# A change to a kernel

A Trainium2 kernel in Tile. Each change is traced through the code before it is run; then its result is given, and at the end why.

## The inputs

From the reference program:

~~~python
D_MODEL = 1024
BATCH = 1
SEQ = 256
DEPTH = 2
BLOCK = 128
HEAD_DIM = 64
N_HEADS_FOX = 16
N_HEADS_DIL = 16
WIDTH_FOX = N_HEADS_FOX * HEAD_DIM
WIDTH_DIL = N_HEADS_DIL * HEAD_DIM
DIL_PATTERNS = ((128, 1), (512, 4), (2048, 16))
N_HEADS_RET = 4
RET_QK_DIM = 256
RET_V_DIM = 512
RET_CHUNK = 128
ROT_BASE = 10000.0
EPS = 1e-6
NEG = -1e30
N_EVEN = (DEPTH + 1) // 2
N_ODD = DEPTH // 2
EVEN_IN = 4 * WIDTH_FOX + N_HEADS_FOX + 4 * WIDTH_DIL
EVEN_MIX = WIDTH_FOX + WIDTH_DIL
ODD_IN = 2 * N_HEADS_RET * RET_QK_DIM + 2 * N_HEADS_RET * RET_V_DIM
ODD_MIX = N_HEADS_RET * RET_V_DIM
f32 = jnp.float32
N_HEADS = 8
N_KV = 2
HPG = N_HEADS // N_KV
ATTN_W = N_HEADS * HEAD_DIM
KV_W = N_KV * HEAD_DIM
CONV_CH = D_MODEL - ATTN_W
CONV_W = 3
D_MIX = ATTN_W + CONV_CH
CMP_BLOCK = 32
CMP_STRIDE = 16
CMP_HIDDEN = 256
SEL_BLOCK = 64
SEL_TOPN = 16
WINDOW = 512
WIN_QBLOCK = 128
SEL_QCHUNK = 64
D_FF = 2816
N_EXPERTS = 8
TOP_K = 2
D_FF_EXPERT = 1408
N_DENSE = (DEPTH + 1) // 2
def setup_inputs(seed=0):
    out = dict(first_inputs(seed))
    for name, value in second_inputs(seed + 1).items():
        if name != "x":
            out[name + "_2"] = value
    return out
def setup_inputs(seed=0):
    import zlib
    import numpy as np
    out = dict(_drawn_inputs(seed))
    spreads = {}
    factors = {'even_norm': 4.29, 'cmp_pos_2': 4.638, 'cmp_b1_2': 8.0, 'cmp_b2_2': 8.0, 'odd_norm': 8.0}
    for name, (base, spread) in spreads.items():
        noise = np.random.default_rng([zlib.crc32(name.encode()), seed]).standard_normal(out[name].shape)
        drawn = base * np.exp(spread * noise) if base else spread * noise
        out[name] = jnp.asarray(drawn.astype(out[name].dtype))
    for name, factor in factors.items():
        out[name] = (out[name] * factor).astype(out[name].dtype)
    return out
~~~

## The kernel

This version passes the check below. Parts that the changes do not touch are left out, as marked.

~~~python
# ... lines 1 to 4 stand in the diff
import concourse.tile as tile
from concourse import mybir
F32 = mybir.dt.float32
F32R = mybir.dt.float32r
BF = mybir.dt.bfloat16
I32 = mybir.dt.int32
AF = mybir.ActivationFunctionType
ALU = mybir.AluOpType
AX = mybir.AxisListType.X
S, D = 256, 1024
# ... lines 15 to 17 left out
class Weights:
    def __init__(self, tc, pools, src):
# ... lines 20 to 23 left out
        self.pieces, self.after = 2, None
# ... lines 25 to 31 left out
    def split(self, upto):
        while self.split_to < min(upto, len(self.src)):
# ... lines 34 to 38 left out
            for c in range(0, w, n):
                d = slice(c, min(c + n, w))
                self.nc.scalar.activation(hi[:, d], t[:, d], AF.Copy)
                with self.tc.issue_after(self.after.ins) if self.after else nullcontext():
# ... lines 43 to 46 left out
    def ahead(self):
        self.split(self.used + 1 + AHEAD)
    def next(self, ahead=True):
        if ahead:
            self.ahead()
        self.split(self.used + 1)
        p = self.parts.pop(self.used)
        self.used += 1
        return p
class Side:
    def __init__(self):
        self.queue, self.active = [], []
        self.every, self.count, self.ticks, self.delay = 1, 0, 0, 1
    def add(self, gen):
        self.queue.append([gen, self.ticks + self.delay])
    def run(self, it):
        it[1] += 1
        it[2] = next(it[0], "end")
        if it[2] == "end":
# ... lines 66 to 70 left out
    def pump(self):
        self.count += 1
        if self.count % self.every == 0:
            self.advance()
    def advance(self):
# ... lines 76 to 79 left out
        if self.queue and self.ticks > self.queue[0][1] and (not self.active or self.active[-1][1] >= 3):
            self.active.append([self.queue.pop(0)[0], 0, None])
# ... lines 82 to 86 left out
class Stack:
    def __init__(self, nc, tc, ctx, a, out, order, dbg=None):
        self.nc, self.tc, self.a, self.out, self.dbg = nc, tc, a, out, dbg or {}
        self.const = ctx.enter_context(tc.tile_pool(name="const", bufs=1))
        self.wpools = [ctx.enter_context(tc.tile_pool(name=n, bufs=b))
                       for n, b in (("w_raw", RAW), ("w_hi", HILO), ("w_lo", HILO))]
        full, half = iter(range(a["wts"].shape[0])), iter(range(a["wth"].shape[0]))
        self.src = [a["wts"][next(full)] if w == 2048 else a["wth"][next(half)] for w in order]
        self.W = Weights(tc, self.wpools, self.src)
        self.ps = ctx.enter_context(tc.tile_pool(name="ps", bufs=7, space=bass.MemoryType.PSUM))
        self.o = ctx.enter_context(tc.tile_pool(name="po", bufs=1, space=bass.MemoryType.PSUM))
        self.sm = ctx.enter_context(tc.tile_pool(name="sm", bufs=3))
        self.side = Side()
        self.pend, self.late, self.update = [], None, []
    def bank(self, shape):
        return self.ps.tile(shape, F32, name="ps")
    def small(self, w, name, dt=F32):
        return self.sm.tile([128, w], dt, name=name)
    def spare(self):
        return self.wpools[0].tile([128, 2048], F32, name="w_raw")[:].rearrange("p (t d) -> p t d", t=2)
    def rows(self, *aps, queue=None):
        t = self.spare()
        for i, ap in enumerate(aps):
            if ap is None:
                continue
            (queue or self.nc.gpsimd).dma_start(t[:, i, :], bass.AP(tensor=ap.tensor, offset=ap.offset,
                                                                  ap=[[0, 128], [1, D]]))
        return [t[:, i, :] for i in range(len(aps))]
    def shift(self, i):
        v = self.nc.vector
        f, t = self.sm.tile([24, 128], F32, name="dr", bufs=1), self.sm.tile([24, 128], BF, name="sh_t", bufs=1)
        for j in range(3):
            self.nc.gpsimd.dma_start(f[8 * j:8 * j + 8], self.a["shifts"][i])
        for j in range(2):
            v.tensor_copy(t[:], f[:])
            v.scalar_tensor_tensor(f[:], t[:], self.pick[:, 8 + j:9 + j], f[:], op0=ALU.mult, op1=ALU.add)
        v.tensor_copy(t[:], f[:])
        return t
    def mm3(self, out, l, r, start, stop):
        t = self.nc.tensor
        t.matmul(out, l[0], r[0], start=start, stop=False, skip_group_check=True)
        t.matmul(out, l[0], r[1], start=False, stop=False, skip_group_check=True)
# ... lines 129 to 137 stand in the diff
        ps = self.bank([128, 2, S])
        for c in range(chunks):
            for k in range(8):
                self.mm3(ps[:, c, :], [t[:, k, c * 128:(c + 1) * 128] for t in w],
                         [t[:, k, :] for t in self.xT], k == 0, k == 7)
            self.side.pump()
        self.pend.append(lambda: done(ps))
    def token_units(self, *dones):
        self.evac()
        ps, ws = [], []
        for tt in range(2):
            for i in range(len(dones)):
                if tt == 0:
                    ws.append([t[:].rearrange("p (k c) -> p k c", k=8) for t in self.W.next(not self.late)])
                    ps.append(self.bank([128, 2, S]))
                for k in range(8):
                    self.mm3(ps[i][:, tt, :], [t[:, k, tt * 128:(tt + 1) * 128] for t in self.xT],
                             [t[:, k, :] for t in ws[i]], k == 0, k == 7)
                self.side.pump()
# ... lines 157 to 172 stand in the diff
            acc = [[self.bank([128, 512]) for _ in range(2)] for _ in range(2)]
        pairs = [chunks[i:i + 2] for i in range(0, len(chunks), 2)]
        view = lambda ts: [t[:].rearrange("p (k c) -> p k c", k=2) for t in ts]
        def mm(tt, n, w, k, c, stop):
            self.mm3(acc[tt][n][:], [t[:, tt * 128:(tt + 1) * 128] for t in parts(c)],
                     [t[:, k, n * 512:(n + 1) * 512] for t in w], first and c == chunks[0], stop)
        for pair in pairs[:-last] if done else pairs:
            self.evac()
            w = view(self.W.next())
            for tt in range(2):
# ... lines 183 to 185 left out
                self.side.pump()
        if done:
            self.evac()
            ws = [view(self.W.next(False)) for _ in pairs[-last:]]
            units = list(zip(ws, pairs[-last:]))
            for tt in range(2):
# ... lines 192 to 199 left out
                if tt == 0:
                    self.W.after = done(0, acc[0])
                    self.W.split(self.W.used + 2)
            self.late = lambda: done(1, acc[1])
        return acc
    def rsqrt(self, var, mul, eps):
        v = self.nc.vector
        x, y, t = self.small(1, "rs_x"), self.small(1, "rs_y"), self.small(1, "rs_t")
        v.tensor_scalar(x[:], var, 0.5 * mul, 0.5 * eps, op0=ALU.mult, op1=ALU.add)
        yi = y[:].bitcast(I32)
        v.tensor_single_scalar(yi, x[:].bitcast(I32), 1, op=ALU.logical_shift_right)
        v.tensor_scalar(yi, yi, -1, 0x5f3759df - (1 << 22) - (1 << 31), op0=ALU.mult, op1=ALU.add)
        for _ in range(3):
# ... lines 213 to 215 left out
    def halves(self):
        return [slice(0, 512), slice(512, 1024)]
    def add_to_x(self, tt, acc, factor):
        for n, d in enumerate(self.halves()):
# ... lines 220 to 222 left out
            else:
                self.nc.vector.scalar_tensor_tensor(xs, xs, factor, acc[n][:], op0=ALU.mult, op1=ALU.add)
    def rms(self, tt, g, out):
        xs = self.x[:, tt, :]
        ss = self.small(1, "ss")
        self.nc.scalar.activation(out, xs, AF.Square, accum_out=ss[:])
        for d in self.halves():
            self.nc.vector.tensor_mul(out[:, d], xs[:, d], g[:, d])
        return self.transpose(tt, out, self.rsqrt(ss[:], 1.0 / D, 1e-6))
    def layer_norm(self, tt, g, b, bT=None, acc=None, rms=None):
        v = self.nc.vector
        xs = self.x[:, tt, :]
        st = self.sm.tile([128, 2, 6], F32, name="ln_st")
        for n, d in enumerate(self.halves()):
            if acc is not None:
                v.scalar_tensor_tensor(xs[:, d], xs[:, d], ALPHA, acc[n][:], op0=ALU.mult, op1=ALU.add)
# ... lines 239 to 241 left out
        mv = self.small(2, "ln_mv")
# ... lines 243 to 250 left out
        def update():
# ... lines 252 to 257 left out
    def transpose(self, tt, src, r, shift=None):
# ... lines 259 to 261 left out
        for n in range(2):
# ... lines 263 to 270 left out
            ins = self.split_into(self.xT[0][:, 4 * n:4 * n + 4, t], self.xT[1][:, 4 * n:4 * n + 4, t], ps[:])
        return ins
    def split_into(self, hi, lo, src, scale=1.0):
        self.acted = self.nc.scalar.activation(hi, src, AF.Copy, scale=scale)
        if scale == 1.0:
            return self.nc.vector.tensor_sub(lo, src, hi.bitcast(F32))
        return self.nc.vector.scalar_tensor_tensor(lo, src, scale, hi.bitcast(F32), op0=ALU.mult, op1=ALU.subtract)
    def dump(self, name, now=False):
        if self.late and not now:
            self.todump = name
        elif name in self.dbg:
            self.nc.gpsimd.dma_start(self.dbg[name].rearrange("(t p) d -> p t d", p=128), self.x[:])
# ... lines 283 to 296 left out
    def softmax(self, P, S1, S0, gate=None):
        v, s = self.nc.vector, self.nc.scalar
        mx, rs = self.small(4, "sm_mx"), self.small(4, "sm_rs")
# ... lines 300 to 338 left out
        for tt in range(2):
# ... lines 340 to 352 left out
        for tt in range(2):
# ... lines 354 to 356 left out
    def even(self):
        nc, a, tc = self.nc, self.a, self.tc
        with ExitStack() as ctx:
# ... lines 360 to 371 left out
            io = ctx.enter_context(tc.tile_pool(name="l0io", bufs=2))
# ... lines 373 to 408 left out
                def f(S1, S0, i):
                    if i:
                        nc.tensor.matmul(S1[:], ones[:], cr[:], start=False, stop=False, skip_group_check=True)
                    else:
                        nc.tensor.matmul(S0[:], ones[:], cr[:, :, 0:128], start=False, stop=False,
                                         skip_group_check=True)
                    self.causal(S1, S0, i)
# ... lines 416 to 430 left out
            def g_done(i, ps):
                th = io.tile([128, 2, S], F32, name="th", bufs=1)
# ... lines 433 to 436 left out
            def attend(i, ch):
                q, kz = pairs.pop(i)
                S1, S0 = self.scores(q, kz, fox(i) if ch < 8 else dil)
                yield "pre"
                P1, P0 = self.softmax(P, S1, S0)
                yield
                PT = self.transpose_p(P, P1, P0)
                yield
                o = self.o.tile([128, S], F32, name="o")
                vt = vs[ch // 2][:].rearrange("p t (c h d) -> p t c h d", c=2, h=2)[:, :, ch % 2]
                self.pv(o, PT, vt[:, 0], vt[:, 1], True, True)
                yt = P.tile([128, S], F32, name="y", bufs=1)
                nc.vector.scalar_tensor_tensor(yt[:], o[:], 0.5, gs[ch // 2][:, ch % 2, :], op0=ALU.mult, op1=ALU.mult)
                self.split_into(y[0][:, ch, :], y[1][:, ch, :], yt[:])
# ... lines 451 to 465 left out
            self.side.drain()
# ... lines 467 to 471 left out
    def odd(self):
        nc, a, tc, v = self.nc, self.a, self.tc, self.nc.vector
        with ExitStack() as ctx:
# ... lines 475 to 480 left out
            io = ctx.enter_context(tc.tile_pool(name="l1io", bufs=1))
# ... lines 482 to 496 left out
            def g_done(h, c, ps):
                if c == 0:
                    gs[h] = io.tile([128, 2, 512], F32, name="gs", bufs=2)
                th = io.tile([128, 2, S], F32, name="rt")
# ... lines 501 to 504 left out
            def retain(h, q, k, vv):
# ... lines 506 to 515 left out
                Ap = [io.tile([128, 3, 128], F32R, name=f"A{j}") for j in range(2)]
                self.split_into(Ap[0][:], Ap[1][:], A[:])
                yield
                o = [self.bank([128, 512]) for _ in range(2)]
                for tt, b, sb, first, last in ((0, 0, 0, True, True), (1, 1, 0, True, False), (1, 2, 1, False, True)):
                    self.mm3(o[tt][:], [t[:, b, :] for t in Ap], [t[:, sb, :] for t in vv], first, last)
                yield
                yn = io.tile([128, 2, 512], F32, name="yn")
                for tt in range(2):
                    st6, mv, mr = self.small(6, "gn_st"), self.small(2, "gn_mv"), self.small(1, "gn_mr")
# ... lines 526 to 530 left out
                while h not in ready:
                    yield
                for tt in range(2):
                    v.scalar_tensor_tensor(yn[:, tt, :], yn[:, tt, :], 0.5, gs[h][:, tt, :], op0=ALU.mult, op1=ALU.mult)
                    ps = self.bank([128, 4, 128])
# ... lines 536 to 538 left out
                    self.split_into(y[0][:, 4 * h:4 * h + 4, d], y[1][:, 4 * h:4 * h + 4, d], ps[:])
                    yield
            for h in range(4):
# ... lines 542 to 544 left out
                for key in ("q", "k"):
                    self.feature_unit(lambda ps, key=key: rot_done(key, ps))
                self.evac()
                self.side.add(retain(h, qk["q"], qk["k"], vs[0]))
# ... lines 549 to 556 left out
            self.side.drain()
            def done(tt, acc):
                self.add_to_x(tt, acc, 1.0)
                ms = self.small(1, "ms")
                nc.scalar.activation(sq, self.x[:, tt, :], AF.Square, accum_out=ms[:])
                v.tensor_scalar(ms[:], ms[:], 1.0 / D, 1e-6, op0=ALU.mult, op1=ALU.add)
                return self.layer_norm(tt, gi, bi, bT, rms=(gf, ms[:]))
            self.out_units(list(range(8, 16)), part, acc, done)
        self.dump("d2")
    def mixer(self, l):
        nc, a, tc, v, s = self.nc, self.a, self.tc, self.nc.vector, self.nc.scalar
        with ExitStack() as ctx:
            big = ctx.enter_context(tc.tile_pool(name="mx", bufs=1))
            cv = ctx.enter_context(tc.tile_pool(name="conv", bufs=1))
            P = ctx.enter_context(tc.tile_pool(name="mxp", bufs=2))
# ... lines 572 to 582 left out
                for t in ks:
                    nc.gpsimd.memset(t[64:128, 0, :].bitcast(F32), 0.0)
                    nc.gpsimd.memset(t[0:64, 1, :].bitcast(F32), 0.0)
            def q_done(j, ps):
                self.split_into(q[0][:, 2 * j:2 * j + 2, :], q[1][:, 2 * j:2 * j + 2, :], ps[:], 0.125)
# ... lines 588 to 593 stand in the diff
                        nc.tensor.transpose(pt[:, i, tt * 128:(tt + 1) * 128], t[:, tt, i * 128:(i + 1) * 128], self.ident)
                q_done(j, pt)
            def k_done(ps):
                for i, n in enumerate(("s", "w")):
                    for g in range(2):
                        r = slice(64 * g, 64 * g + 64)
                        self.split_into(kz[n][0][r, g, :], kz[n][1][r, g, :], ps[r, i, :])
            def v_done(ps):
                s.activation(vv[:], ps[:], AF.Copy)
# ... lines 603 to 612 stand in the diff
                vt = vv[:, :, o0:o0 + 128].rearrange("p t (g d) -> p t g d", g=2)
                c0 = 16 if kind == "w" else 8
                gate = [gt[:, tt, c0:c0 + 8].rearrange("p (g h) -> p g h", g=2)[:, :, p] for tt in range(2)]
                S1, S0 = self.scores([t[:, p, :] for t in q], kz[kind], self.causal)
                yield "pre"
                P1, P0 = self.softmax(P, S1, S0, gate)
                yield
                PT = self.transpose_p(P, P1, P0)
                yield
                if kind == "s":
                    outs[p] = self.o.tile([128, S], F32, name="o")
                self.pv(outs[p], PT, vt[:, 0], vt[:, 1], kind == "s", kind == "w")
                if kind == "w":
                    v.tensor_copy(osum[:, p, :], outs[p][:])
            zs = {}
            def uc_done(c, ps):
                u = cv.tile([128, S], F32, name="u")
                s.activation(u[:], ps[:, 0, :], AF.Copy)
                zs[c] = cv.tile([128, S + 2], F32, name="z", bufs=2)
                nc.gpsimd.memset(zs[c][:, 0:2], 0.0)
                v.tensor_mul(zs[c][:, 2:S + 2], u[:], ps[:, 1, :])
            def bg_done(j, ps):
                for i in range(2):
                    c = 2 * j + i
                    t = cv.tile([128, S], F32, name="t")
                    z = zs[c]
                    v.tensor_scalar(t[:], z[:, 2:S + 2], wc[:, c, 2:3], None, op0=ALU.mult)
                    v.scalar_tensor_tensor(t[:], z[:, 1:S + 1], wc[:, c, 1:2], t[:], op0=ALU.mult, op1=ALU.add)
                    v.scalar_tensor_tensor(t[:], z[:, 0:S], wc[:, c, 0:1], t[:], op0=ALU.mult, op1=ALU.add)
                    v.tensor_mul(t[:], t[:], ps[:, i, :])
                    self.split_into(yc[0][:, c, :], yc[1][:, c, :], t[:])
            with tc.tile_pool(name="cmp", bufs=1) as cp:
# ... lines 645 to 662 left out
                def c_done(ps):
                    for c in range(2):
# ... lines 665 to 674 left out
                        for h in range(2):
                            for g in range(2):
                                v.tensor_add(wf[:, 8 * h:8 * h + 8, g, :],
                                             wb[:, g, h:h + 15, :].rearrange("p m b -> p b m"),
                                             pos[:, c, 8 * h:8 * h + 8, None].to_broadcast([128, 8, 15]))
                        self.split_into(win[c][0][:, 0:480], win[c][1][:, 0:480],
                                        wf[:].rearrange("p j g n -> p (j g n)"))
                hid = [cp.tile([32, 2, 256], F32, name=f"hid{j}") for j in range(2)]
                def hidden(c):
                    hp = self.bank([128, 256])
                    for h in range(2):
                        self.evac()
                        w = [t[:].rearrange("p (k c) -> p k c", k=8) for t in self.W.next()]
                        for k in range(8):
# ... lines 689 to 710 stand in the diff
                            nc.tensor.matmul(kp[64 * g:64 * g + 64, :], w2[:, 0, k, :], hT[:, 0, k, 15 * g:15 * g + 15],
                                             start=k == 0, stop=k == 1, skip_group_check=True)
                    kf = cp.tile([128, 15], F32, name="vf")
                    v.tensor_scalar(kf[:], kp[:], b2k[:], None, op0=ALU.add)
                    for g in range(2):
                        r = slice(64 * g, 64 * g + 64)
                        hi, lo = (t[r, 64 * g:64 * g + 576].rearrange("p (a b) -> p a b", b=144)[:, :, 0:15] for t in Z)
                        src = kf[r, None, :].to_broadcast([64, 4, 15])
                        s.activation(hi, src, AF.Copy)
                        v.tensor_sub(lo, src, hi.bitcast(F32))
                    hr = cp.tile([128, 2, 2, 4, 16], F32, name="wb")
                    nc.gpsimd.memset(hr[:], 0.0)
                    for k in range(2):
                        v.tensor_copy(hr[:, k, :, :, 0:15],
                                      hT[:, 1, k, 0:30].rearrange("p (g n) -> p g n", g=2)[:, :, None, :]
                                      .to_broadcast([128, 2, 4, 15]))
                    vp = self.bank([128, 64])
                    for k in range(2):
                        nc.tensor.matmul(vp[:], hr[:, k].rearrange("p g h n -> p (g h n)"), w2[:, 1, k, :],
                                         start=k == 0, stop=k == 1, skip_group_check=True)
                    vf = cp.tile([128, 64], F32, name="vf")
                    v.tensor_add(vf[:], vp[:], b2v[:])
# ... lines 733 to 744 stand in the diff
                                            self.ident)
                    e = cp.tile([128, 2, 8, 16], F32, name="sc")
                    ms = cp.tile([128, 2, 2, 8], F32, name="vf")
                    mx, sm = ms[:, 0], ms[:, 1]
                    for tt in range(2):
                        v.tensor_add(e[:, tt], pt[:, tt], self.cma[:, tt, None, :].to_broadcast([128, 8, 16]))
                    v.reduce_max(mx, e[:], axis=AX)
                    for tt in range(2):
                        v.tensor_sub(e[:, tt], e[:, tt], mx[:, tt, :, None].to_broadcast([128, 8, 16]))
                    s.activation(e[:], e[:], AF.Exp)
                    v.reduce_sum(sm, e[:], axis=AX)
                    v.reciprocal(sm, sm)
                    v.tensor_mul(sm, sm, gt[:, :, 0:8])
# ... lines 758 to 785 stand in the diff
            self.evac()
            part = lambda c: [t[:, c % 4, :] for t in (q if c < 4 else yc)]
            self.side.drain()
            for p in range(4):
# ... lines 790 to 792 left out
                self.split_into(q[0][:, p, :], q[1][:, p, :], osum[:, p, :])
            self.out_units([4, 5, 6, 7, 0, 1, 2, 3], part, done=lambda tt, acc: self.layer_norm(tt, g, b, bT, acc))
        self.dump(f"d{3 + 2 * l}")
    def ffn(self):
        nc, a, tc, v = self.nc, self.a, self.tc, self.nc.vector
        with ExitStack() as ctx:
            big = ctx.enter_context(tc.tile_pool(name="ff", bufs=1))
# ... lines 800 to 816 stand in the diff
            self.token_units(*(lambda ps, j=j: up_tokens(j, ps) for j in range(3)))
            for j in range(3, 22):
                self.feature_unit(lambda ps, j=j: up_done(j, ps))
            g, b = self.rows(a["ln2_g_2"][0], a["ln2_b_2"][0])
# ... lines 821 to 823 left out
        self.dump("d4")
    def moe(self):
        nc, a, tc, v, s = self.nc, self.a, self.tc, self.nc.vector, self.nc.scalar
        with ExitStack() as ctx:
            big = ctx.enter_context(tc.tile_pool(name="moe", bufs=1))
            io = ctx.enter_context(tc.tile_pool(name="moeio", bufs=2))
            big_ = lambda n, sh, dt=F32: big.tile([128] + sh, dt, name=n)
            iota, before, lower = big_("iota", [S]), big_("before", [2, 128], BF), big_("lower", [8, 8])
            nc.gpsimd.dma_start(iota[:], a["iota"])
            nc.gpsimd.dma_start(lower[:], a["lower"])
            bf = io.tile([128, 2, 128], F32, name="beforef", bufs=1)
# ... lines 835 to 865 stand in the diff
                nc.tensor.matmul(pp[:, 1, :], before[:, 0, :], selb[:, 1, :], start=True, stop=False, skip_group_check=True)
                nc.tensor.matmul(pp[:, 1, :], one, selb[:, 0, :], start=False, stop=True, skip_group_check=True)
# ... lines 868 to 886 stand in the diff
                Dm = io.tile([128, 2, 2, 128], F32R, name="D")
                for tt in range(2):
                    for i in range(2):
                        v.tensor_scalar(Dm[:, tt, i, :], iota[:, base:base + 128], slot[:, tt, e + i:e + i + 1], None,
                                        op0=ALU.is_equal)
                yield
                xt = [[io.tile([128, 8, 128], F32R, name=f"xe{j}", bufs=3) for j in range(2)] for _ in range(2)]
                for k in range(0, 8, 2):
                    ps = self.bank([128, 2, 2, 128])
                    for kk in range(2):
                        d = slice((k + kk) * 128, (k + kk + 1) * 128)
                        for tt in range(2):
                            for j in range(2):
                                nc.tensor.matmul(ps[:, kk], hp[j][:, tt, d], Dm[:, tt], start=tt + j == 0, stop=tt + j == 2,
                                                 skip_group_check=True)
                    for i in range(2):
                        self.split_into(xt[i][0][:, k:k + 2], xt[i][1][:, k:k + 2], ps[:, :, i])
                    yield
                DT, gs = io.tile([128, 2, 2, 128], F32R, name="DT"), self.small(2, "gs")
                pt, pg = self.bank([128, 2, 2, 128]), self.bank([128, 2])
                for i in range(2):
                    for tt in range(2):
                        nc.tensor.transpose(pt[:, i, tt, :], Dm[:, tt, i, :].bitcast(F32), self.ident)
                        nc.tensor.matmul(pg[:, i:i + 1], Dm[:, tt, i, :].bitcast(F32), gate[:, tt, e + i:e + i + 1],
                                         start=tt == 0, stop=tt == 1, skip_group_check=True)
                s.activation(DT[:], pt[:], AF.Copy)
# ... lines 913 to 916 left out
            def up(W, e):
                x, _, _ = xe[e]
                he = hes[e] = io.tile([128, 11, 128], F32, name="he")
                for j in range(0, 11, 2):
                    n = min(2, 11 - j)
                    ps = self.bank([128, 2, 2, 128])
                    for i in range(n):
                        w = [t[:].rearrange("p (k c) -> p k c", k=8) for t in W.next()]
                        for k in range(8):
                            self.mm3(ps[:, i], [t[:, k, :] for t in x], [t[:, k, :] for t in w], k == 0, k == 7)
                        self.side.pump()
                    th = io.tile([128, 2, 128], F32, name="th")
                    s.activation(th[:, :n], ps[:, :n, 0, :], AF.Tanh, scale=0.5)
                    v.scalar_tensor_tensor(th[:, :n], th[:, :n], 1.0, ps[:, :n, 0, :], op0=ALU.add, op1=ALU.mult)
                    v.scalar_tensor_tensor(he[:, j:j + n], th[:, :n], 0.5, ps[:, :n, 1, :], op0=ALU.mult, op1=ALU.mult)
                    yield
            def down(W, e):
                he = hes.pop(e)
                hT = [io.tile([128, 11, 128], F32R, name=f"hT{j}", bufs=1) for j in range(2)]
                for c in range(0, 11, 4):
                    n = min(4, 11 - c)
                    ps = self.bank([128, 4, 128])
                    for i in range(n):
                        nc.tensor.transpose(ps[:, i, :], he[:, c + i, :], self.ident)
                    self.split_into(hT[0][:, c:c + n], hT[1][:, c:c + n], ps[:, :n])
                acc = [self.bank([128, 512]) for _ in range(2)]
                for c in range(0, 11, 2):
                    n = min(2, 11 - c)
                    w = [t[:, :1024 * n].rearrange("p (k c) -> p k c", k=n) for t in W.next()]
# ... lines 946 to 949 left out
                    self.side.pump()
                return acc
            def scatter(e, acc, direct=False):
                _, DT, gs = xe.pop(e)
                y = [io.tile([128, D], F32R, name=f"ye{j}", bufs=1) for j in range(2)]
# ... lines 955 to 959 left out
                yield
# ... lines 961 to 973 left out
            def experts(W, base):
                for _ in gather(0, base):
                    pass
                run = up(W, 0)
                for e in range(8):
                    if e % 2 and e < 7:
                        self.side.add(gather(e + 1, base))
                    for _ in run:
                        pass
                    self.side.drain()
                    if e < 7:
                        run = up(W, e + 1)
                        next(run)
                    self.side.add(scatter(e, down(W, e), e == 7))
                self.side.drain()
            first = self.W.used
            experts(self.W, 0)
            rv = nc.values_load(most[0:1, 0:1])
# ... lines 992 to 1011 left out
def _cols(w, *cols):
    u = np.concatenate([c if getattr(c, "ndim", 0) == 2 else w[:, c] for c in cols], axis=1)
    return np.ascontiguousarray(u.reshape(8, 128, -1).transpose(1, 0, 2)).reshape(128, -1)
def _rows(w, chunks):
    return np.concatenate([w[c * 128:(c + 1) * 128] for c in chunks], axis=1)
def _sl(a, n):
    return slice(a, a + n)
def even_weights(i):
    w, wo = i["even_w_in"][0], i["even_w_out"][0]
    zero = np.zeros((D, 112), np.float32)
    us = []
    for half in (1, 0):
        q = 4112 if half else 0
        k, v, g = (q + 1024, q + 2048, q + 3072)
        for j in range(4):
            us.append(_cols(w, _sl(v + 256 * j, 256)))
            if half and j == 0:
                us.append(_cols(w, _sl(4096, 16), zero))
            us.append(_cols(w, _sl(g + 256 * j, 256)))
            for e in (2 * j, 2 * j + 1):
                us.append(_cols(w, _sl(q + 128 * e, 128), _sl(k + 128 * e, 128)))
    us += [_rows(wo, (c, c + 1)) for c in list(range(8, 16, 2)) + list(range(0, 8, 2))]
    return us
def odd_weights(i):
    w, wo = i["odd_w_in"][0], i["odd_w_out"][0]
    us = []
    for h in range(4):
        v, g = 2048 + 512 * h, 4096 + 512 * h
        us += [_cols(w, _sl(v, 256)), _cols(w, _sl(v + 256, 256))]
        gu = [_cols(w, _sl(g, 256)), _cols(w, _sl(g + 256, 256))]
        us += gu[:h == 0]
        for q in (256 * h, 1024 + 256 * h):
            us.append(_cols(w, slice(q, q + 256, 2), slice(q + 1, q + 256, 2)))
        us += gu[h == 0:]
    return us + [_rows(wo, (c, c + 1)) for c in range(0, 16, 2)]
def mixer_weights(i, l):
# ... lines 1048 to 1055 stand in the diff
    u, b, c = 1304, 1816, 2328
    for j in range(2):
        us += [_cols(w, _sl(u + 128 * e, 128), _sl(c + 128 * e, 128)) for e in (2 * j, 2 * j + 1)]
        us.append(_cols(w, _sl(b + 256 * j, 256)))
    wo = np.concatenate([wo[heads], wo[512:]])
    return us + [_rows(wo, (c, c + 1)) for c in (4, 6, 0, 2)]
def ffn_weights(i):
    g, u, d = (i["ffn_" + n + "_2"][0] for n in ("wg", "wu", "wd"))
    us = [_cols(np.concatenate([g[:, _sl(128 * j, 128)], u[:, _sl(128 * j, 128)]], axis=1), slice(None)) for j in range(22)]
    return us + [_rows(d, (c, c + 1)) for c in range(0, 22, 2)]
def moe_weights(i):
    us = [_cols(np.concatenate([i["moe_router_2"][0], np.zeros((D, 120), np.float32)], axis=1), slice(None))]
    last = []
    for e in range(8):
        g, u, d = (i["moe_" + n + "_2"][0, e] for n in ("wg", "wu", "wd"))
        up = [_cols(np.concatenate([g[:, _sl(128 * j, 128)], u[:, _sl(128 * j, 128)]], axis=1), slice(None))
              for j in range(11)]
        us += up[:2] + last + up[2:]
        last = [_rows(d, (c, c + 1)) for c in range(0, 10, 2)] + [_rows(d, (10,))]
    return us + last
def constants():
# ... lines 1077 to 1081 left out
    c["dm"] = np.concatenate([np.where(n > 0, np.log(np.maximum(n, 1)), NEG), np.where(s <= t, 0.0, NEG)],
                             axis=1).astype(np.float32)
    inv = (1.0 / (np.float32(10000.0) ** np.linspace(0.0, 1.0, 128, dtype=np.float32))).astype(np.float32)
    ang = np.arange(S, dtype=np.float32)[None, :] * inv[:, None]
    c["cossin"] = np.stack([np.cos(ang), np.sin(ang)], axis=1)
    h = np.arange(128)[:, None, None] // 16
    bm = (h == np.arange(4)[None, :, None] + 4 * np.arange(2)[None, None, :]).astype(np.float32)
    n = np.arange(16)[None, None, :]
    seen = (16 * n + 31 <= np.arange(128)[:, None, None] + 128 * np.arange(2)[None, :, None]) & (n < 15)
    c["cst"] = np.concatenate([m.reshape(128, -1) for m in (
        np.eye(128), bm, np.where(seen, 0.0, NEG), seen)], axis=1).astype(np.float32)
    j = np.arange(24)[:, None]
    c["pick"] = np.concatenate([j % 8 == np.arange(8), -(j >= 8 * np.arange(1, 3)).astype(np.float32)], axis=1)
    c["pick"] = c["pick"].astype(np.float32)
    c["iota"] = np.broadcast_to(np.arange(S, dtype=np.float32), (128, S)).copy()
    c["before"] = np.stack([(t < s).astype(np.float32), np.ones((128, 128), np.float32)], axis=1)
    c["lower"] = np.broadcast_to((np.arange(8)[None, :] < np.arange(8)[:, None]).astype(np.float32), (128, 8, 8)).copy()
    lg = np.log1p(-np.power(2.0, -5.0 - np.arange(4.0)))
    rel = np.arange(S)[None, None, :] - np.arange(128)[:, None, None]
    c["dec"] = np.where(rel >= 0, np.exp(lg[None, :, None] * np.maximum(rel, 0)) / 16, 0.0).astype(np.float32)
    return c
def layout(i, upto=99):
# ... lines 1104 to 1121 left out
    c["b2k"] = np.concatenate([i["cmp_b2_2"][:, 0], i["cmp_b2_2"][:, 0]], axis=1)[:, :, None]
    c["b2v"] = np.ascontiguousarray(i["cmp_b2_2"][:, 1])
    c.update(x=i["x"][0], even_norm=i["even_norm"][0], odd_norm=i["odd_norm"][0], even_b_f=i["even_b_f"][0][:, None],
# ... lines 1125 to 1142 left out
~~~

## The check

Each version is built for the chip and then run in the instruction-level simulator with its race detector on. The run must end, and the outputs must be finite and agree with the reference within bounds. A version can fail by a data race, a semaphore race, a deadlock, NaN or inf, wrong values, a read of memory that it has not written, or a refusal by the build. The simulator fills memory that was never written with NaN and refuses most reads of bytes that still belong to an earlier tile. Tile gives a tile its slot at its first write; tiles of one tag take their slots in the order in which the code first writes them, while other ready work may be reordered; a deadlock over slots is found when the kernel is built. The race detector takes semaphore waits and drains, with what follows from them, as order. Queue order serves between TensorE's matmuls and transposes, except in the row-tile case below; on another engine it does not order a compute instruction's write after an earlier compute instruction's read, whatever the distance. It also counts as data races, when nothing orders them, two engines on one PSUM bank and 32-partition quadrant, reads included; two matmuls from different row tiles of one tiling mode into one bank and quadrant; and two Pool instructions in which different Q7 cores both read or both write the same 16 partitions, the cores being counted from each operand's start partition. A wait on an engine's compute instruction covers its earlier compute instructions. Most reads of SBUF or PSUM bytes last written under another tensor's name are refused, padding included.

## Change 1, to the kernel above

~~~diff
--- before.py
+++ after.py
@@ -1,4 +1,5 @@
 import math
+from inspect import isgenerator
 from contextlib import ExitStack, nullcontext
 import numpy as np
 import concourse.bass as bass
@@ -129,9 +130,12 @@
         t.matmul(out, l[1], r[0], start=False, stop=stop, skip_group_check=True)
     def evac(self):
         self.side.pre()
+        again = []
         for f in self.pend:
-            f()
-        self.pend = []
+            g = f() if callable(f) else f
+            if isgenerator(g) and next(g, "end") != "end":
+                again.append(g)
+        self.pend = again
     def feature_unit(self, done, chunks=2):
         self.evac()
         w = [t[:, :1024 * chunks].rearrange("p (k c) -> p k c", k=8) for t in self.W.next()]
@@ -157,16 +161,22 @@
             self.finish()
         for done, p in zip(dones, ps):
             self.pend.append(lambda done=done, p=p: done(p))
-    def finish(self):
+    def finish(self, ahead=True):
         if self.late:
             self.W.after = self.late()
             self.late = None
-            with self.tc.issue_after(self.W.after.ins):
-                for f in self.update:
-                    f()
-            self.update = []
-            self.dump(self.todump, True)
-            self.W.ahead()
+            if ahead:
+                self.pend.append(self.rows_later())
+                self.W.ahead()
+    def rows_later(self):
+        for _ in range(3):
+            yield
+        self.normalise()
+    def normalise(self):
+        for f in self.update:
+            f()
+        self.update = []
+        self.dump(self.todump, True)
     def out_units(self, chunks, parts, acc=None, done=None, last=4):
         first = acc is None
         if first:
@@ -588,6 +598,7 @@
             def q_tokens(j, ps):
                 t = P.tile([128, 2, S], F32, name="P1")
                 s.activation(t[:], ps[:], AF.Copy)
+                yield
                 pt = self.bank([128, 2, S])
                 for tt in range(2):
                     for i in range(2):
@@ -603,10 +614,14 @@
             def gates_done(ps):
                 th = cv.tile([32, S], F32, name="t")
                 s.activation(th[:], ps[0:32, 0, :], AF.Tanh, scale=0.5)
+                yield
                 pt = self.bank([128, 2, 32])
                 for tt in range(2):
                     nc.tensor.transpose(pt[:, tt, :], th[:, tt * 128:(tt + 1) * 128], self.ident[0:32, 0:32])
                 v.tensor_scalar(gt[:], pt[:], 0.5, 0.5, op0=ALU.mult, op1=ALU.add)
+                for p in range(4):
+                    for kind in ("s", "w"):
+                        self.side.add(attend(p, kind))
             outs = {}
             def attend(p, kind):
                 o0 = 64 * 2 * (kind == "w")
@@ -689,22 +704,25 @@
                             j = 30 * (8 * h + k)
                             self.mm3(hp[:], [t[:, j:j + 128] for t in win[c]], [t[:, k, :] for t in w],
                                      h == 0 and k == 0, h == 1 and k == 7)
+                            if k % 4 == 3:
+                                self.side.pump()
                     v.tensor_add(hid[0][:, c, :], hp[0:32, :], b1[:, c, :])
                 hT = cp.tile([128, 2, 2, 32], F32, name="hT")
-                def gelu():
+                def compress():
                     x, u = (h[:] for h in hid)
                     v.tensor_mul(u, x, x)
                     v.tensor_scalar(u, u, 0.044715, 1.0, op0=ALU.mult, op1=ALU.add)
                     v.tensor_mul(u, u, x)
                     s.activation(u, u, AF.Tanh, scale=0.7978845608028654)
                     v.scalar_tensor_tensor(u, u, 1.0, x, op0=ALU.add, op1=ALU.mult)
+                    yield
                     ps = self.bank([128, 2, 2, 32])
                     for c in range(2):
                         for k in range(2):
                             nc.tensor.transpose(ps[:, c, k, :], hid[1][:, c, k * 128:(k + 1) * 128],
                                                 self.ident[0:32, 0:32])
                     s.activation(hT[:], ps[:], AF.Copy, scale=0.5)
-                def compressed():
+                    yield
                     kp = self.bank([128, 15])
                     for g in range(2):
                         for k in range(2):
@@ -733,12 +751,13 @@
                     for p in range(4):
                         v.tensor_mul(vblk[:, p], vf[:, None, :].to_broadcast([128, 2, 64]),
                                      self.bm[:, p, :, None].to_broadcast([128, 2, 64]))
-                def cmp_scores():
+                    yield
                     ps = self.bank([128, S])
                     for p in range(4):
                         self.mm3(ps[:], [t[:, 128 * p:128 * p + 128] for t in Z], [t[:, p, :] for t in q], p == 0, p == 3)
                     sc = cp.tile([128, S], F32, name="sc")
                     s.activation(sc[:], ps[:], AF.Copy)
+                    yield
                     pt = self.bank([128, 2, 8, 16])
                     for tt in range(2):
                         nc.tensor.transpose(pt[:, tt].rearrange("p h n -> p (h n)"), sc[:, tt * 128:(tt + 1) * 128],
@@ -758,28 +777,26 @@
                     for tt in range(2):
                         v.tensor_mul(e[:, tt], e[:, tt], sm[:, tt, :, None].to_broadcast([128, 8, 16]))
                         v.tensor_mul(e[:, tt], e[:, tt], self.cmm[:, tt, None, :].to_broadcast([128, 8, 16]))
+                    yield
                     pb = self.bank([128, S])
                     for tt in range(2):
                         nc.tensor.transpose(pb[:, tt * 128:(tt + 1) * 128], e[:, tt].rearrange("p h n -> p (h n)"),
                                             self.ident)
                     s.activation(PcT[:], pb[:], AF.Copy)
                 self.token_units(v_done, *(lambda ps, j=j: q_tokens(j, ps) for j in range(2)))
+                self.feature_unit(c_done)
                 self.feature_unit(k_done)
                 self.feature_unit(gates_done, 1)
-                self.side.every = 2
-                for p in range(4):
-                    for kind in ("s", "w"):
-                        self.side.add(attend(p, kind))
-                self.feature_unit(c_done)
+                self.side.every = 1
                 for c in range(2):
                     hidden(c)
-                gelu()
+                steps = compress()
+                next(steps)
                 for j in range(2):
-                    for c in (2 * j, 2 * j + 1):
-                        self.feature_unit(lambda ps, c=c: uc_done(c, ps))
-                        if j == 0:
-                            (compressed, cmp_scores)[c]()
-                    self.feature_unit(lambda ps, j=j: bg_done(j, ps))
+                    for f in (lambda ps, j=j: uc_done(2 * j, ps), lambda ps, j=j: uc_done(2 * j + 1, ps),
+                              lambda ps, j=j: bg_done(j, ps)):
+                        self.feature_unit(f)
+                        next(steps, None)
                     if j == 0:
                         g, b = self.rows(a["ln1_g_2"][l], a["ln1_b_2"][l])
                         bT = self.shift(1 + l)
@@ -800,17 +817,18 @@
             io = ctx.enter_context(tc.tile_pool(name="ffio", bufs=2))
             h = [big.tile([128, 22, S], F32R, name=f"h{i}") for i in range(2)]
             def up_done(j, ps):
-                th = io.tile([128, S], F32, name="th")
+                th = io.tile([128, S], F32, name="th", bufs=3)
                 nc.scalar.activation(th[:], ps[:, 0, :], AF.Tanh, scale=0.5)
                 v.scalar_tensor_tensor(th[:], th[:], 1.0, ps[:, 0, :], op0=ALU.add, op1=ALU.mult)
                 v.scalar_tensor_tensor(th[:], th[:], 0.5, ps[:, 1, :], op0=ALU.mult, op1=ALU.mult)
                 self.split_into(h[0][:, j, :], h[1][:, j, :], th[:])
             def up_tokens(j, ps):
-                th = io.tile([128, 2, 128], F32, name="th")
-                pt = self.bank([128, S])
+                th = io.tile([128, 2, 128], F32, name="th", bufs=3)
                 nc.scalar.activation(th[:], ps[:, :, 0:128], AF.Tanh, scale=0.5)
                 v.scalar_tensor_tensor(th[:], th[:], 1.0, ps[:, :, 0:128], op0=ALU.add, op1=ALU.mult)
                 v.scalar_tensor_tensor(th[:], th[:], 0.5, ps[:, :, 128:256], op0=ALU.mult, op1=ALU.mult)
+                yield
+                pt = self.bank([128, S])
                 for tt in range(2):
                     nc.tensor.transpose(pt[:, tt * 128:(tt + 1) * 128], th[:, tt, :], self.ident)
                 self.split_into(h[0][:, j, :], h[1][:, j, :], pt[:])
@@ -835,31 +853,21 @@
             nc.gpsimd.dma_start(bf[:], a["before"])
             v.tensor_copy(before[:], bf[:])
             gate, slot, most = big_("gate", [2, 8]), big_("slot", [2, 8]), big_("most", [1], I32)
-            def route(ps):
-                t = self.small
-                r8 = lambda n, dt=F32: io.tile([128, 2, 8], dt, name="r_" + n, bufs=1)
-                l, rank, sel, selb, ex = r8("l"), r8("rank"), r8("sel"), r8("selb", BF), r8("ex")
-                for tt in range(2):
-                    v.tensor_copy(l[:, tt], ps[:, tt])
-                for tt in range(2):
-                    c = [io.tile([128, 8, 8], F32, name=f"r_c{j}", bufs=1) for j in range(2)]
-                    other = l[:, tt, None, :].to_broadcast([128, 8, 8])
-                    own = l[:, tt, :, None].to_broadcast([128, 8, 8])
-                    v.tensor_tensor(c[0][:], other, own, op=ALU.is_gt)
-                    v.tensor_tensor(c[1][:], other, own, op=ALU.is_equal)
-                    v.tensor_mul(c[1][:], c[1][:], lower[:])
-                    v.tensor_add(c[0][:], c[0][:], c[1][:])
-                    v.reduce_sum(rank[:, tt, :], c[0][:], axis=AX)
-                v.tensor_scalar(sel[:], rank[:], 2.0, None, op0=ALU.is_lt)
-                v.tensor_copy(selb[:], sel[:])
-                mx, sm = t(2, "r_mx"), t(2, "r_sm")
-                v.reduce_max(mx[:], l[:], axis=AX)
-                v.tensor_sub(ex[:], l[:], mx[:, :, None].to_broadcast([128, 2, 8]))
-                s.activation(ex[:], ex[:], AF.Exp)
-                v.tensor_mul(ex[:], ex[:], sel[:])
-                v.reduce_sum(sm[:], ex[:], axis=AX)
-                v.reciprocal(sm[:], sm[:])
-                v.tensor_mul(gate[:], ex[:], sm[:, :, None].to_broadcast([128, 2, 8]))
+            r8 = lambda n, dt=F32: io.tile([128, 2, 8], dt, name="r_" + n, bufs=1)
+            l, rank, sel, selb, ex = r8("l"), r8("rank"), r8("sel"), r8("selb", BF), r8("ex")
+            def ranks(tt, ps):
+                v.tensor_copy(l[:, tt], ps)
+                c = [io.tile([128, 8, 8], F32, name=f"r_c{j}", bufs=1) for j in range(2)]
+                other = l[:, tt, None, :].to_broadcast([128, 8, 8])
+                own = l[:, tt, :, None].to_broadcast([128, 8, 8])
+                v.tensor_tensor(c[0][:], other, own, op=ALU.is_gt)
+                v.tensor_tensor(c[1][:], other, own, op=ALU.is_equal)
+                v.tensor_mul(c[1][:], c[1][:], lower[:])
+                v.tensor_add(c[0][:], c[0][:], c[1][:])
+                v.reduce_sum(rank[:, tt, :], c[0][:], axis=AX)
+                v.tensor_scalar(sel[:, tt], rank[:, tt], 2.0, None, op0=ALU.is_lt)
+                v.tensor_copy(selb[:, tt], sel[:, tt])
+            def slots():
                 pp = self.bank([128, 3, 8])
                 one = before[:, 1, :]
                 nc.tensor.matmul(pp[:, 0, :], before[:, 0, :], selb[:, 0, :], start=True, stop=True, skip_group_check=True)
@@ -868,19 +876,35 @@
                 for tt in range(2):
                     nc.tensor.matmul(pp[:, 2, :], one, selb[:, tt, :], start=tt == 0, stop=tt == 1, skip_group_check=True)
                 v.scalar_tensor_tensor(slot[:], pp[:, 0:2, :], 1.0, sel[:], op0=ALU.add, op1=ALU.mult)
-                v.tensor_scalar(slot[:], slot[:], -1.0, None, op0=ALU.add)
-                v.reduce_max(mx[:, 0:1], pp[:, 2, :], axis=AX)
-                v.tensor_copy(most[:], mx[:, 0:1])
+                last = v.tensor_scalar(slot[:], slot[:], -1.0, None, op0=ALU.add)
+                top = self.small(1, "r_top")
+                v.reduce_max(top[:], pp[:, 2, :], axis=AX)
+                v.tensor_copy(most[:], top[:])
+                return last
+            def gates():
+                mx, sm = self.small(2, "r_mx"), self.small(2, "r_sm")
+                v.reduce_max(mx[:], l[:], axis=AX)
+                v.tensor_sub(ex[:], l[:], mx[:, :, None].to_broadcast([128, 2, 8]))
+                s.activation(ex[:], ex[:], AF.Exp)
+                v.tensor_mul(ex[:], ex[:], sel[:])
+                v.reduce_sum(sm[:], ex[:], axis=AX)
+                v.reciprocal(sm[:], sm[:])
+                v.tensor_mul(gate[:], ex[:], sm[:, :, None].to_broadcast([128, 2, 8]))
             w = [t[:, :1024].rearrange("p (k c) -> p k c", k=8) for t in self.W.next(False)]
             ps = self.bank([128, 2, 8])
             for tt in range(2):
                 for k in range(8):
                     self.mm3(ps[:, tt, :], [t[:, k, tt * 128:(tt + 1) * 128] for t in self.xT],
                              [t[:, k, 0:8] for t in w], k == 0, k == 7)
-                self.finish()
-            route(ps)
+                ranks(tt, ps[:, tt])
+                self.finish(False)
+            self.W.after = slots()
+            self.normalise()
             hp = [t[:].rearrange("p k s -> p (k s)").rearrange("p (t d) -> p t d", t=2) for t in self.xT]
-            self.split_into(hp[0], hp[1], self.x[:])
+            for tt in range(2):
+                for d in self.halves():
+                    self.split_into(hp[0][:, tt, d], hp[1][:, tt, d], self.x[:, tt, d])
+            gates()
             nc.gpsimd.tensor_scalar(self.x[:], self.x[:], ALPHA, None, op0=ALU.mult)
             xe = {}
             def gather(e, base):
@@ -1048,8 +1072,8 @@
     w, wo = i["w_in_2"][l], i["w_o_2"][l]
     heads = np.arange(512).reshape(2, 4, 64).transpose(1, 0, 2).reshape(512)
     us = [_cols(w, _sl(896, 128), _sl(1152, 128)), _cols(w, heads[0:256]), _cols(w, heads[256:512]),
-          _cols(w, _sl(768, 128), _sl(1024, 128)), _cols(w, _sl(1280, 24), np.zeros((D, 104), np.float32)),
-          _cols(w, _sl(512, 256))]
+          _cols(w, _sl(512, 256)), _cols(w, _sl(768, 128), _sl(1024, 128)),
+          _cols(w, _sl(1280, 24), np.zeros((D, 104), np.float32))]
     for c in range(2):
         w1 = i["cmp_w1_2"][l, c].reshape(2, 8, 128, 256)
         us += [np.ascontiguousarray(w1[h].transpose(1, 0, 2)).reshape(128, 2048) for h in range(2)]
~~~

### Trace

1. Hunks in order.
- Import of `isgenerator`.
- `evac` now steps generators held in `self.pend`.
- `finish` splits into `finish(ahead)`, `rows_later` and `normalise`. The late write of `self.x`, and its use of the g/b rows, which sit in a `w_raw` slot from `spare()`, move some units later, outside `issue_after`.
- `q_tokens` yields after filling a `P1` tile (pool mxp, bufs=2).
- `gates_done` yields after filling `t` (conv, bufs=1), then adds the attends.
- `hidden` pumps the side while `hp` (one ps bank) accumulates.
- `gelu`/`compressed`/`cmp_scores` become one generator with five yields; c moves before k, and `every` becomes 1.
- ffn: tag `th` goes to bufs=3, and `up_tokens` yields.
- moe: `route` splits into `ranks`, `slots` and `gates`; the split of x goes by halves.
- `mixer_weights` reorders its units.

2. Does `evac` handle every entry? Entries are lambdas or generator objects. `g = f() if callable(f) else f` calls lambdas, and a generator object is not callable, so it is taken as is. A plain done returns None, so `isgenerator` drops it. A lambda around `q_tokens`, `up_tokens` or `gates_done` returns a generator, which gets its first `next` at once and is kept if it yields. `again` preserves order. Closed.

3. Mixer trips by hand. `token_units(v, q0, q1)` runs `finish()` after tt=0, so pend = [rows, v, q0, q1].
- evac 1 (c unit): rows yield 1; v done; q0 and q1 fill two `P1` tiles, read all of their banks and yield.
- evac 2 (k unit): rows yield 2; q0 and q1 transpose and write q; `c_done` runs.
- evac 3 (gates unit): rows yield 3; `k_done` runs.
- evac 4 (hidden c=0, h=0): `normalise`; gates fills `th` and yields.
- evac 5 (h=1): gates finishes gt and adds eight attends.

The first `hidden` matmul reads `win`, written at evac 2. Attends read q (evac 2), kz (evac 3), vv (evac 1) and gt (evac 5, before `self.side.add`). `attend` is a nested function bound well before evac 5 executes. Every read follows its write in code, so Tile sees the dependencies.

4. Do held tiles exceed their slots? `P1` has two slots and two holders between evac 1 and 2, and softmax comes only after evac 5. The tag `t` in conv has one slot; `th` holds it from evac 4 to 5, and the next user, `bg_done`, comes after both hiddens. No cycle there.

5. Weight order against consumption. Consumption is v, q0, q1, c, k, gates, then the four w1 halves. The new list is (896,1152), heads, heads, (512,256), (768,1024), (1280,24 plus zeros). Each matches: c is full width, and gates has 128 columns, read through `t[:, :1024 * chunks]` with chunks=1. `order` picks between `wts` and `wth` by width; the line that builds it is left out. Hidden order, u and b units are unchanged.

6. `compress` steps. The initial `next` runs the gelu to yield 1, after both `hidden` calls wrote `hid[0]`. j=0: hT, then Z and vblk, then sc. j=1: e, then `PcT` and the end; the seventh call has default None. `PcT` is thus written before the final p loop. Shared tags with bufs=1: `sc` is last read by the transposes before `e` is first written; `vf` serves kf, vf and ms in turn, each consumed within its own step; `wb` for hr comes after `c_done` finished its own. Does `e`, held over yield 5, meet another `sc`? None follows. Closed.

7. PSUM with 7 banks. Inside `hidden` at h=1, `hp` is live. `evac` empties pend banks first. An attend holds S1 and S0 between "pre" and softmax, and a next one starts only when `self.active[-1][1] >= 3`, by when the former's scores have been read. `transpose_p`'s bank use is left out, but 1 + 2 + its banks is no more than the pattern of a `feature_unit` with `ps` live at its pump. Compress after a `feature_unit` adds kp, then vp, beside one pending ps, as the former `compressed` was placed. `self.o` is filled by kind s and copied out by kind w, in queue order, with no other user until after `drain`. An attend matmul with `start=True` between `hp` accumulations lands in another bank, and the Trainium skill on PSUM confines the `first_mm` clear to the bank containing the output, so `hp` keeps its sum.

8. `normalise` delayed: who reads `self.x` in between? In mixer and ffn the units read xT, and x is next touched by the closing `layer_norm`, long after evac 4. In ffn, evac 4 falls at j=6. In odd there are more than four evacs before its `done`. `dump(self.todump, True)` moves along with the update, before any new name is set. Nothing stale.

9. Do the g/b rows in `w_raw` make a slot deadlock? They already stayed live throughout the preceding `out_units` stream and up to `finish`; now they stay live over four more units. No new `rows` call falls in those units: mixer's is in j=0, ffn's after j=21. The update needs only x, statistics and rows, not a later weight, so it can be scheduled while a load waits for the slot. The printed lines hold no cycle. RAW and the load lines are left out.

10. Small tiles held by the update (`rs_y`, bufs=3) serve two tt, and after `finish` has run the late one no further `rsqrt` or `layer_norm` runs in mixer or ffn before evac 4. Fine.

11. ffn `th`: evac 1 holds three of 3 slots. At evac 2 the three generators come first in pend and finish, then `up_done(3)` takes a slot. Later units hold none across evacs. Growth is 1 KiB in a pool beside h of 45,056 bytes; the total cannot be formed.

12. moe. `ranks(0, ps[:, 0])` runs after the tt=0 group; then `finish(False)` runs late, writing the second xT half, and the tt=1 group follows. Its `start=True` clears bits only; l[:,0] is copied from a finished group, and Tile serialises the bank. `slots` reads selb for both tt after both `ranks`, and `pp` is fully written before `slot` and `top`. `r_top` [128,1] replaces `mx[:, 0:1]`. `last` is an instruction result like the former `tensor_sub`, so `.ins` serves. At tt=1 `self.late` is None, so nothing repeats.

13. `normalise()` comes before the four split pieces, so hp gets normalised x. hp overlays xT, whose router matmuls precede it in code under the same tile. The pieces tt × d cover all 2048 columns. `gates` writes `gate` before any `gather`, and the Pool scaling of x follows the splits' reads; cross-engine order is Tile's. `hi.bitcast(F32)` on slices stands elsewhere too.

14. `every` stays at 1 after mixer unless an unseen line sets it; moe's side work is drained before each `xe` use through `self.side.drain()`, so only pacing changes.

15. Weighing: no fault followed from the printed lines. The riskiest new access is the attends' read of `gt`, now filled one evac late; it is closed by adding them after `v.tensor_scalar(gt[:], pt[:], 0.5, 0.5, ...)`. Residual risk lies in slot deadlock over `w_raw` or PSUM, through lines left out. The forecast is a pass.

Verdict before the run: it passes the check (chance of passing: 82 in 100).

### Result

The version passed the check.

## Why change 1 passed

A near version read memory that it had not written, or went out of bounds:

~~~text
RuntimeError: Attempt to read data for sbuf tensor gt_5574 (id: 582) accessed memory that's potentially conflicting with
  - y1_3347 (line 486, 
~~~

From that version to this one:

~~~diff
--- before.py
+++ after.py
@@ -620,4 +620,7 @@
                     nc.tensor.transpose(pt[:, tt, :], th[:, tt * 128:(tt + 1) * 128], self.ident[0:32, 0:32])
                 v.tensor_scalar(gt[:], pt[:], 0.5, 0.5, op0=ALU.mult, op1=ALU.add)
+                for p in range(4):
+                    for kind in ("s", "w"):
+                        self.side.add(attend(p, kind))
             outs = {}
             def attend(p, kind):
@@ -786,7 +789,4 @@
                 self.feature_unit(gates_done, 1)
                 self.side.every = 1
-                for p in range(4):
-                    for kind in ("s", "w"):
-                        self.side.add(attend(p, kind))
                 for c in range(2):
                     hidden(c)
~~~

It holds because the attends are queued by the code that writes what they read. `gates_done` now yields after its Tanh, so `gt` is written one `evac` later, at the second unit of `hidden(0)`. Meanwhile `hidden` has gained `if k % 4 == 3: self.side.pump()`, two pumps per weight unit, and `every` is 1. Work queued before the hiddens can therefore advance during the first unit, before the second `evac` resumes `gates_done`.

The near version queued the eight attends right after `self.feature_unit(gates_done, 1)`, which only appends the done to `pend`. An attend hands slices of `gt` to the softmax as `gate`. Its reads could then be issued in the code before `v.tensor_scalar(gt[:], pt[:], 0.5, 0.5, ...)`. Tile derives dependencies from accesses already traced, so a later write cannot order an earlier read. The message fits: `gt_5574` was read while its bytes still conflicted with `y1_3347`. It does not print the reading instruction; the softmax's gate read is the likely one.

The passing version calls `self.side.add(attend(p, kind))` immediately after that `tensor_scalar`, so no attend starts before the write is traced. The rule, a tile must be written in code order before most reads of it, follows from how Tile derives dependencies, the check's text and the message.

The trace in hindsight. Steps 3 and 15 decided it: `gt` filled at evac 5, eight attends added only afterwards, and this read named as the riskiest. The near run confirms that choice. 

Recounted: five yields and seven `next` calls in `compress`, `normalise` at evac 4, j=6 in ffn, 45,056 bytes for `h`, 1 KiB of growth all agree.

Step 7 on the banks of `transpose_p` and step 9 on the `w_raw` slots rested on left-out lines; step 9 also did not place the `rows` calls of `odd`. Step 3's `self.finish()` is printed in the diff, unconditional inside the `tt` loop, and finds `self.late` None the second time. The pass settles that this build meets no deadlock over slots or banks; a run on a chip is not run.

To carry over. When a done callback becomes a generator that writes a tile after its yield, check that side work reading that tile is queued after that write in code order, especially where new pumps can advance it earlier.
